# A change to a kernel

A Trainium2 kernel in Tile. Each change is traced through the code before it is run; then its result is given, and at the end why.

## The inputs

From the reference program:

~~~python
D_MODEL = 1024
BATCH = 1
SEQ = 2048
DEPTH = 1
HEAD_DIM = 64
A_Q_HEADS = 8
A_KV_HEADS = 2
A_WINDOW = 128
B_GROUPS = ((128, 1), (512, 4), (2048, 16))
B_HEADS_PER_GROUP = 8
A_WIDTH = A_Q_HEADS * HEAD_DIM
B_WIDTH = B_HEADS_PER_GROUP * HEAD_DIM
N_BRANCHES = 2
N_BUCKETS = 32
MAX_DISTANCE = 1024
REL_HEADS = A_Q_HEADS + len(B_GROUPS) * B_HEADS_PER_GROUP
PROJ_SIZES = (A_WIDTH, A_KV_HEADS * HEAD_DIM, A_KV_HEADS * HEAD_DIM,
              len(B_GROUPS) * B_WIDTH, len(B_GROUPS) * B_WIDTH, len(B_GROUPS) * B_WIDTH,
              A_WIDTH, B_WIDTH, N_BRANCHES * D_MODEL)
IN_WIDTH = sum(PROJ_SIZES)
EPS = 1e-6
NEG_INF = -1e30
kernel_name = "hybrid_gated_window_dilated_attention_block"
_drawn_inputs = setup_inputs
def setup_inputs(seed: int = 0) -> dict:
    key = jax.random.key(seed)
    ks = jax.random.split(key, 16)
    f32 = jnp.float32
    x = jax.random.normal(ks[0], (BATCH, SEQ, D_MODEL), f32)
    norm_gain = 1.0 + 0.02 * jax.random.normal(ks[1], (DEPTH, D_MODEL), f32)
    w_in = jax.random.normal(ks[2], (DEPTH, D_MODEL, IN_WIDTH), f32) * D_MODEL ** -0.5
    q_norm_a = 1.0 + 0.02 * jax.random.normal(ks[3], (DEPTH, HEAD_DIM), f32)
    k_norm_a = 1.0 + 0.02 * jax.random.normal(ks[4], (DEPTH, HEAD_DIM), f32)
    q_norm_b = 1.0 + 0.02 * jax.random.normal(ks[5], (DEPTH, HEAD_DIM), f32)
    k_norm_b = 1.0 + 0.02 * jax.random.normal(ks[6], (DEPTH, HEAD_DIM), f32)
    sink_a = 0.5 * jax.random.normal(ks[7], (DEPTH, A_Q_HEADS), f32)
    rel_bias = 0.5 * jax.random.normal(ks[8], (N_BUCKETS, REL_HEADS), f32)
    w_branch_a = jax.random.normal(ks[9], (DEPTH, A_WIDTH, D_MODEL), f32) * A_WIDTH ** -0.5
    w_branch_b = jax.random.normal(ks[10], (DEPTH, B_WIDTH, D_MODEL), f32) * B_WIDTH ** -0.5
    b_merge = 0.1 * jax.random.normal(ks[11], (DEPTH, N_BRANCHES, D_MODEL), f32)
    w_out = jax.random.normal(ks[12], (DEPTH, D_MODEL, D_MODEL), f32) * D_MODEL ** -0.5
    return {"x": x, "norm_gain": norm_gain, "w_in": w_in, "q_norm_a": q_norm_a,
            "k_norm_a": k_norm_a, "q_norm_b": q_norm_b, "k_norm_b": k_norm_b,
            "sink_a": sink_a, "rel_bias": rel_bias, "w_branch_a": w_branch_a,
            "w_branch_b": w_branch_b, "b_merge": b_merge, "w_out": w_out}
def setup_inputs(seed=0):
    import zlib
    import numpy as np
    out = dict(_drawn_inputs(seed))
    spreads = {}
    factors = {'norm_gain': 8.0,
     'q_norm_a': 8.0,
     'k_norm_a': 8.0,
     'q_norm_b': 8.0,
     'k_norm_b': 8.0,
     'sink_a': 8.0,
     'rel_bias': 3.027,
     'b_merge': 8.0}
    for name, (base, spread) in spreads.items():
        noise = np.random.default_rng([zlib.crc32(name.encode()), seed]).standard_normal(out[name].shape)
        drawn = base * np.exp(spread * noise) if base else spread * noise
        out[name] = jnp.asarray(drawn.astype(out[name].dtype))
    for name, factor in factors.items():
        out[name] = (out[name] * factor).astype(out[name].dtype)
    return out
~~~

## The kernel

This version passes the check below. Parts that the changes do not touch are left out, as marked.

~~~python
from contextlib import ExitStack
import heapq
import numpy as np
import concourse.bass as bass
import concourse.tile as tile
from concourse import mybir
from concourse.masks import make_identity
F32 = mybir.dt.float32
F16 = mybir.dt.float16
I32 = mybir.dt.int32
U16 = mybir.dt.uint16
BF16 = mybir.dt.bfloat16
AF = mybir.ActivationFunctionType
OP = mybir.AluOpType
AX = mybir.AxisListType
PSUM = bass.MemoryType.PSUM
DRAM = bass.MemoryType.DRAM
# ... lines 18 to 20 left out
NCH = D // 128
# ... lines 22 to 25 left out
PSC = 2.0 ** 14
VSC = 2.0 ** -20
SX = 2.0 ** 10
SE = S + 256
DCS = (3, 1, 5, 0, 4, 2, 7)
NG = 6
BCS = (0, 4, 1, 5, 2, 6, 3, 7)
def unit_order():
    us = [("A", 0, 0)]
    for p in range(4):
        us.append(("B", p, 1))
        if p == 0:
            us.append(("A", 1, 0))
        us.append(("B", p, 2))
        us.append(("B", p, 0))
    return us
UNITS = unit_order()
NU = len(UNITS)
NPAIR = 8 * NU
EVAC = (0.015, 0.025, 0.099)
NORM = (0.028, 0.136, 0.32, 0.626, 0.744, 0.904, 0.962, 1.033, 1.118)
LS = 2.887
LAGS = {'A': (-0.21, 0.002, 0.019, 0.144, 0.276, 0.337, 0.417), 'B': (-0.156, -0.001, 0.042, 0.169, 0.19, 0.379, 0.525)}
LV = {'A': 1.111, 'B': 1.829}
OUT = 0.007
B_LAST = 0.763
DRAIN = 0.8
A_MERGE = (0.085, 0.258, 0.51, 0.671, 1.503, 0.761)
B_MERGE = (-0.037, 0.133, 0.333, 0.507, 0.665, 1.053)
Y_PART = (-0.097, 0.483, 0.709, 0.893, 0.943)
Y_DMA = (-0.097, 0.45, 0.55, 1.05, 1.13, 1.2, 1.25)
Y_MAX_DMA = (0.026, 1.4, 1.45)
GATE = (-0.123, -0.064, 0.329)
W_STEP = (0.4, 0.465, 1.9, 0.445, 4.197, 0.146, 0.342)
W_MAX = (3.762, 3.892)
G_PREP = (5.907, 6.882, 7.102, 7.671, 7.712, 7.812, 7.942)
N_PREP = (6.3, 7.15, 7.753)
B_GAP = (0.4, 0.138, 0.231)
Y_FREE = 0.15
G_LATE = {6: 0.2, 9: 0.2, 7: 0.2}
Y_MAX = (0.026, 0.815, 0.839)
Y_MAX_A = (0.026, 1.9, 1.95)
X_LOAD = (15.23, 15.24, 18.98, 18.99, 23.61, 30.1, 23.62, 30.09, 30.58, 30.56, 30.55, 30.57, 33.96, 32.57, 32.55, 34.01)
X_SQ = (18.89, 18.9, 18.99, 19, 24.3, 30.11, 24.51, 30.24, 30.89, 30.62, 30.62, 30.62, 37.13, 44.55, 39.37, 40.39)
X_GROUPS = {(0,): (19.24, 19.72, False), (1,): (19.75, 19.76, False), (2, 3): (19.9, 20.54, False), (4, 5, 6, 7): (30.37, 30.48, False), (8, 9, 10, 11): (30.9, 33.71, False), (12, 13, 14, 15): (44.56, 44.57, False)}
X_PE = {0: (19.73, 'DVE', 19.74, 21.64, 21.65, 19.74, 19.88, 23.62), 1: (19.86, 'DVE', 19.87, 19.88, 21.57, 19.87, 20.18, 23.03), 2: (22.35, 'POOL', 24.76, 25.84, 26.01, 23.48, 25.57, 26.5), 3: (22.91, 'DVE', 23.58, 26.05, 27.83, 24.49, 26.48, 26.92), 4: (30.49, 'DVE', 32.46, 34.41, 34.42, 30.51, 31.01, 32.55), 5: (30.61, 'DVE', 33.39, 33.47, 38.01, 32.03, 32.32, 34.66), 6: (30.49, 'DVE', 34.23, 35.31, 36.43, 37.5, 37.74, 39.35), 7: (30.49, 'DVE', 30.88, 30.89, 31.06, 31.89, 32.12, 35.04), 10: (36.95, 'POOL', 41.96, 45.01, 49.86, 38.74, 45.56, 45.57), 13: (44.58, 'POOL', 50.78, 53.44, 61.29, 48.12, 64.82, 66.98)}
X_DMA = {8: (37.42, 37.43, 43.39, 43.4), 9: (36.06, 36.07, 39.46, 46.11), 11: (34.85, 36.01, 38.39, 38.4), 12: (45.91, 47.44, 48.36, 51.17), 14: (48.63, 56.1, 63.34, 63.35), 15: (46.56, 62.9, 60.99, 62.9)}
X_GN = 18.97
X_G = {0: [(18.9, 19.5), (18.98, 19.51), (18.99, 19.52), 20.36, 21.01, (22.18, 21.66), (24.66, 24.75)], 1: [(22.79, 23.6), (24.47, 23.69), (24.48, 24.31), 24.64, 24.67, (25.93, 25.62), (26.36, 26.13)], 2: [(34.02, 34.03), (37.02, 41.25), (44.25, 45.42), 47.43, 64.83, (67.54, 81.0), (67.55, 81.01)]}
X_W = {'ld': [32.56, 33.99, 33.97, 33.98], 'wg': [37.1, 37.13, 48.78, 36.57], 'ws': [47.23, 63.91, 63.05, 53.79], 'wsum': 66.92, 'wp': 67.32, 'wh': [71.31, 71.02, 67.33, 67.96], 'wl': [74.9, 77.74, 79.0, 70.09]}
X_BANK = {(0, 0): 's', (0, 1): 's', (1, 0): 's', (1, 1): 'pv', (2, 1): 'pv', (3, 0): 's', (3, 1): 'pv', (2, 0): 's', (4, 1): 's', (7, 0): 'pv', (7, 1): 'pv', (5, 1): 's', (4, 0): 's', (5, 0): 'pv', (6, 0): 's', (6, 1): 's', (10, 1): 's', (10, 0): 'pv', (13, 1): 's', (13, 0): 'pv'}
X_MM = ((24.96, 0, 0, (0,)), (26.37, 1, 0, (0,)), (28.74, 0, 0, (1,)), (34.42, 1, 0, (1,)), (40.35, 0, 1, (0, 1)), (40.36, 1, 1, (0, 1)), (53.58, 0, 2, (0, 1)), (63.4, 1, 2, (0, 1)), (73.93, 0, 3, (0, 1)), (74.84, 1, 3, (0, 1)))
X_EV = {(0, 0): (33.0, 34.18), (0, 1): (35.07, 38.26), (1, 0): (45.63, 45.64), (1, 1): (55.06, 62.89), (2, 0): (66.33, 66.34), (2, 1): (65.75, 65.76), (3, 0): (77.45, 77.47), (3, 1): (77.29, 86.83)}
X_WARM = ((6.01, 46), (19.8, 14), (20.47, 25))
# ... lines 80 to 93 stand in the diff
T_W = (0.3, 5.5, 1.1, 8.5, 0.9, 15.6, 16.1, 17.0, 0.9, 0.8)
T_B = (20.0, 6.5, 1.55, 0.8)
T_BR = (7.0, 0.95, 20.0, 9.0, 34.0)
T_A = (0.3, 0.2, 1.5, 0.8, 1.2)
T_M = (16.0, 14.0, 2.0, 2.0, 1.0)
T_OUT = (0.1, 0.1, 1.431, 2.0)
FILLS = ((2, None, (2, 2, 4, 5)), (3, 0, (8, 9, 10, 12)), (4, 1, (17, 18, 20, 21)), (5, 2, (24, 25, 26, 28)), (6, 4, (40, 41, 42, 44)), (9, 7, (64, 65, 66, 68)), (7, 10, (88, 89, 90, 92)), (8, 13, (116, 116, 118, 118)))
XT_BUFS = 14
RING = 576
KQ_COPY = 0.45
V_SLOTS = 12
PT_BUFS = 4
N_BIAS_A = 384
N_BIAS_B = 256
def block_kernel(tc, x, w_units, w_gate, w_mrg, w_brn, w_out, w_bra, gain, qkg, sink, bias_a, bias_b, b_merge, out):
    nc = tc.nc
    V = nc.vector
    A = nc.scalar
    G = nc.gpsimd
    T = nc.tensor
    es = ExitStack()
    cst = es.enter_context(tc.tile_pool(name="cst", bufs=1))
    xs = ExitStack()
    xp = xs.enter_context(tc.tile_pool(name="xp", bufs=1, side="right"))
    wp = es.enter_context(tc.tile_pool(name="wp", bufs=2))
    us = es.enter_context(tc.tile_pool(name="us", bufs=1))
    pj_p = es.enter_context(tc.tile_pool(name="pj", bufs=2, space=PSUM))
    main = ExitStack()
    sm = main.enter_context(tc.tile_pool(name="sm", bufs=2))
    ubuf = us.tile([128, 192], F32, name="ubuf")
    ucount = [0]
    def ucol():
        ucount[0] += 1
        return ubuf[:, ucount[0] - 1:ucount[0]]
    dr = es.enter_context(tc.tile_pool(name="dr", bufs=1, space=DRAM))
    done = set()
    idf = cst.tile([128, 128], F32, name="idf")
    make_identity(nc, idf[:])
    ones = cst.tile([128, 128], F32, name="ones")
    V.memset(ones[:], 1.0)
    XH = xp.tile([128, NCH, SE], F16, name="XH")
    XL = xp.tile([128, NCH, SE], F16, name="XL")
    gn = cst.tile([128, NCH], F32, name="gn")
    def pow2(mx, name):
        m = sm.tile([128, 1], F32, name="pw_m")
        V.tensor_scalar(m[:], mx, 2.0 ** -14, None, OP.max)
        p = sm.tile([128, 1], F32, name="pw_p")
        V.tensor_scalar(p[:].bitcast(I32), m[:].bitcast(I32), 0x7F800000, None, OP.bitwise_and)
        r = sm.tile([128, 1], F32, name="pw_r")
        V.reciprocal(r[:], p[:])
        s = ucol()
        inv = ucol()
        V.tensor_scalar(s[:], r[:], 2.0 ** 14, None, OP.mult)
        V.tensor_scalar(inv[:], p[:], 2.0 ** -14, None, OP.mult)
        return s, inv
    wtiles, wgs = {}, {}
    def raw_tile():
        return wp.tile([128, NCH, 384], F32, name="wraw", bufs=1)
    def w_load(u, parts=(0, 1, 2, 3)):
        if u not in wtiles:
            wtiles[u] = [raw_tile()]
# ... lines 155 to 188 left out
    def w_square(u, i):
        raw = wtiles[u][0]
        if len(wtiles[u]) == 1:
            wtiles[u] += [wp.tile([128, NCH, 384], F16, name="wh"), wp.tile([128, NCH, 384], F16, name="wl"),
# ... lines 193 to 221 left out
    def w_lo(u, i):
# ... lines 223 to 230 left out
        done.add(("w", u, i))
        if all(("w", u, k) in done for k in range(4)):
            done.add(("w", u))
# ... lines 234 to 269 left out
    zd = [dr.tile([2, S, 132], F32, name=f"zd{p}") for p in range(4)]
    ytd = [dr.tile([128, S], F32, name=f"ytd{c}") for c in range(8)]
    gtd = [dr.tile([128, S], F32, name=f"gtd{c}") for c in range(8)]
    mgd = {k: dr.tile([128, S], F32, name=f"mgd{k}") for k in range(16)}
    xsd = [dr.tile([128, 4, 4, 2, 512], F16, name=f"xsd{p}") for p in range(2)]
    sx = us.tile([128, 7, 2, 512], F16, name="sx")
# ... lines 276 to 284 left out
    def tproj(ps, wh, wl, c0, q, nch=NCH, XHt=XH, XLt=XL, ch0=0):
        for f in tproj_list(ps, wh, wl, c0, q, nch, XHt, XLt, ch0):
            f()
    def tproj_list(ps, wh, wl, c0, q, nch=NCH, XHt=XH, XLt=XL, ch0=0):
# ... lines 289 to 309 left out
    def g_square(c, i=None):
        if len(gw[c]) == 1:
            pool = gp if c > 1 else sp0
            bufs = 1 if c > 1 else 2
            gw[c] += [pool.tile([128, NCH, 128], F16, name="gh", bufs=bufs),
                      pool.tile([128, NCH, 128], F16, name="gl", bufs=bufs),
# ... lines 316 to 335 left out
    def g_lo(c, i=None):
# ... lines 337 to 339 left out
        done.add(("g", c, i))
        if i is None or all(("g", c, k) in done for k in range(2)):
            done.add(("g", c))
    def g_step(c, q):
        assert ("g", c) in done
# ... lines 345 to 348 left out
    def gate_steps(ps, c, q, ih, m):
# ... lines 350 to 360 left out
        def store():
            d = gtd[c] if m is None else mgd[m]
            nc.sync.dma_start(out=d[:, 512 * q:512 * q + 512], in_=th[0][:])
            done.add(("gt", c, q))
        return tanh, gate, store
    heap, seq = [], [0]
    def at(t, f, *args):
        seq[0] += 1
        heapq.heappush(heap, (t, seq[0], f, args))
# ... lines 370 to 374 left out
    def chain(steps):
        steps = sorted(steps, key=lambda e: e[0])
        done = [0]
        def go(k):
            if done[0] < k or steps[k][1](*steps[k][2:]) is False:
                at(now[0] + .04, go, k)
            else:
                done[0] = k + 1
        for k, e in enumerate(steps):
# ... lines 384 to 404 left out
    def x_square(t):
# ... lines 406 to 408 left out
        jk = sp0.tile([128, D], F16, name="jk")
# ... lines 410 to 421 left out
    def x_scale(t, engine):
        if engine == "ACT":
            A.activation(xts[t][:], xts[t][:], AF.Copy, scale=x_norm(t))
        elif engine == "POOL":
# ... lines 426 to 429 left out
    def x_hi_rows(t):
        xhs[t] = [sp0.tile([128, D], F16, name="xrow", bufs=4)[:], xts[t][:, :D // 2].bitcast(F16)]
# ... lines 432 to 434 left out
    def x_turn_rows(t, k):
        nc.sync.dma_start_transpose(out=(XH, XL)[k][:, :, 128 * t:128 * t + 128], in_=xhs[t][k])
        done.add(("x", t, k))
# ... lines 438 to 443 left out
    def x_hi(t, h):
        A.activation(XH[:, 4 * h:4 * h + 4, 128 * t:128 * t + 128], xps[t, h], AF.Copy)
    def x_lo(t, h):
        ts = slice(128 * t, 128 * t + 128)
        V.tensor_tensor(XL[:, 4 * h:4 * h + 4, ts], xps[t, h], XH[:, 4 * h:4 * h + 4, ts], OP.subtract)
        done.add(("x", t, h))
# ... lines 450 to 465 left out
    def warm(n):
        ps = pj_p.tile([128, 512], F32, name="pj")
        v = ones[:].bitcast(F16)
# ... lines 469 to 478 left out
    for t, (b, engine, *steps) in X_PE.items():
        at(b, x_scale, t, engine)
        for k, d in enumerate(steps):
# ... lines 482 to 487 left out
    for t in range(2):
        for k in range(2):
            at(X_END[0] + 1.2 * (2 * t + k), x_again, t, (XH, XL)[k])
# ... lines 491 to 507 left out
    for pos, c, q, halves in X_MM:
# ... lines 509 to 512 left out
        assert ("g", c) in done and all(("x", t, h) in done for i in halves for t in (4 * q + 2 * i, 4 * q + 2 * i + 1) for h in range(2))
        n = 256 * len(halves)
        o = 256 * halves[0]
        mm = [(ch, w, X) for ch in range(NCH) for w, X in ((0, XH), (0, XL), (1, XH))]
        for k, (ch, w, X) in enumerate(mm):
# ... lines 518 to 530 left out
    class Unit:
        def __init__(self, u):
            self.kind, self.idx, self.g = UNITS[u]
            self.u = u
            assert ("w", u) in done
# ... lines 536 to 545 left out
            self.v, self.kq, self.t, self.done = {}, {}, {}, {}
# ... lines 547 to 580 left out
    def subset(X, un, r, c):
        o = (128 * c or S // un.d) - 64 if un.shift else 128 * c
        return xclass((XH, XL)[X], un.g, r)[:, :, o:o + 128]
    ring = wk.tile([128, 6, 2 * RING], F16, name="kq", bufs=1)
    blocks = [0]
    vring = wk.tile([128, V_SLOTS, 2, 130], F16, name="vt", bufs=1)
    vfree = list(range(V_SLOTS))
    G.memset(vring[:, :, :, HD:HD + 1], 2.0 ** -14)
    class Pair:
# ... lines 590 to 593 left out
        def matmuls(self, i):
# ... lines 595 to 597 left out
            h, lo = subset(0, un, r, c), subset(1, un, r, c)
            for ch in range(NCH):
                for lhs, rhs in ((h, un.wh), (h, un.wl), (lo, un.wh)):
# ... lines 601 to 604 left out
        def plan(self, e):
# ... lines 606 to 608 left out
            steps = (self.square, self.stats, self.newton, self.scale, self.gain, self.hi, self.lo, self.swap, self.turn)
# ... lines 610 to 630 left out
        def square(self):
            n = 2 * self.nh * HD
            self.sp = wk.tile([128, 2, 6, 2, HD], F16, name="spl")
# ... lines 634 to 654 left out
        def hi(self):
# ... lines 656 to 658 left out
        def lo(self):
# ... lines 660 to 665 left out
        def turn(self):
            un = self.un
            for i, (r, c) in enumerate(self.subsets):
# ... lines 669 to 675 left out
        def edge(self, r, c, o):
# ... lines 677 to 680 left out
            elif un.n == 4:
                A.activation(ring[:, :, o + 512:o + 576], ring[:, :, o:o + 64], AF.Copy)
                un.kq[r, 4] = ring, o + 512
            else:
                first = wk.tile([128, 6, 64], F16, name="kq0", bufs=1)
# ... lines 686 to 689 left out
    class Item:
        def __init__(self, un, r, i, h0):
# ... lines 692 to 698 left out
            elif n == 1:
# ... lines 700 to 709 left out
        def plan(self, s):
            un = self.un
            steps = (self.room, self.logits, self.maxima, self.exps, self.hi, self.lo, self.turn)
# ... lines 713 to 770 left out
        def hi(self):
            n = 2 * len(self.segs)
            self.sp = wk.tile([128, 1536], F16, name="p2", bufs=3)[:, :256 * n]
            A.activation(self.sp[:, :128 * n], self.pr, AF.Copy, scale=PSC)
        def lo(self):
            n = 2 * len(self.segs)
            V.scalar_tensor_tensor(self.sp[:, 128 * n:], self.pr, PSC, self.sp[:, :128 * n], OP.mult, OP.subtract)
        def turn(self):
            n = 2 * len(self.segs)
            pt = wk.tile([128, 1536], F16, name="pt16", bufs=PT_BUFS)[:, :256 * n]
# ... lines 781 to 783 left out
        def values(self):
            un, n = self.un, len(self.segs)
            self.po = pv_p.tile([128, 2, 72], F32, name="pv")
            for j in range(2):
                vh = 0 if un.kind == "A" else j
                for k, (p, c0, w) in enumerate(((self.ph, 0, HD + 1), (self.ph, 66, HD), (self.pl, 0, HD + 1))):
                    for s, key in enumerate(self.segs):
# ... lines 791 to 796 left out
        def z_load(self):
            un, q = self.un, self.i // 2
            assert all(("z", un.idx, g, r, i) in done for g in (1, 2) for r in range(DIL[g]) for i in range(16 // DIL[g]))
# ... lines 800 to 804 left out
        def out(self, T0):
# ... lines 806 to 813 left out
            elif un.g == 0:
# ... lines 815 to 821 left out
        def z_store(self):
# ... lines 823 to 826 left out
            done.add(("z", un.idx, un.g, self.r, self.i))
    class YPart:
        def __init__(self, chunk, q, y):
            self.chunk, self.q, self.y = chunk, q, y
        def load(self):
            assert ("gt", self.chunk, self.q) in done
# ... lines 833 to 951 left out
    def window(u):
        v = raw_tile()[:].rearrange("p a b -> p (a b)")
# ... lines 954 to 969 left out
    def mg_step(q, k):
        ps = pj_p.tile([128, 512], F32, name="pj")
        assert ("w", NU) in done
# ... lines 973 to 979 left out
                      (t + W_STEP[2] + W_STEP[3] * i, w_square, u + 1, i),
                      (t + W_STEP[4] + W_STEP[3] * i, w_hi, u + 1, i),
                      (t + W_STEP[4] + W_STEP[5] + W_STEP[3] * i, w_lo, u + 1, i)]
        chain(steps + [(t + d, f, u + 1) for d, f in zip(W_MAX, (w_sum, w_pow))])
    for c, u, slots in FILLS:
        for q, k in enumerate(slots):
            fill.setdefault(k, []).append((g_step, c, q))
        if c == 2:
            continue
        t = 8 * u
        at(t + G_PREP[0] - .01, window, u)
        for i in range(2):
            at(t + G_PREP[0] + B_GAP[1] * i, lambda u=u, c=c, i=i: g_load(c, pre[u][0], (i,)))
        chain([(t + G_PREP[1] + .1 * i, g_gain, c, i) for i in range(2)]
              + [(t + d, f, c) for d, f in zip(G_PREP[2:6] + (G_PREP[6] + G_LATE.get(c, 0),), (g_square, g_sum, g_pow, g_hi, g_lo))])
    for k in range(8):
        u = 3 + k
        t = 8 * u
        if all(w != u for _, w, _ in FILLS):
            at(t + G_PREP[0] - .01, window, u)
        for j in range(4):
            at(t + N_PREP[0] + B_GAP[2] * j, piece_load, u, k, j)
        for half in range(2):
            at(t + N_PREP[1 + half], piece_square, u, k, half)
    chain([(98.0, piece_sum), (98.3, piece_pow)])
    for q in range(4):
        fill.setdefault(NPAIR + q, []).extend((mg_step, q, k) for k in range(2))
    def x_sums(ts, p, c):
        v1, v2, v3, v4 = (sx[:, i].rearrange("p a b -> p (a b)").bitcast(F32) for i in range(4))
        def whole(o, ch, tok):
            tok += 512 * p
            V.tensor_tensor(o, XH[:, ch, tok:tok + 512], XL[:, ch, tok:tok + 512], OP.add)
        def hi(v, i):
            A.activation(sx[:, 4 + i % 3, 0], v, AF.Copy, scale=X_SC[i])
        def lo(v, i):
            V.scalar_tensor_tensor(sx[:, 4 + i % 3, 1], v, X_SC[i], sx[:, 4 + i % 3, 0], OP.mult, OP.subtract)
            at(now[0] + X_SUM[1], store, i)
        def store(i):
            nc.sync.dma_start(out=xsd[p][:, i, c], in_=sx[:, 4 + i % 3])
            done.add(("xs", p, i, c))
        steps = ((whole, v1, c, 1024), (whole, v2, c + 4, 1024), (V.tensor_tensor, v2, v1, v2, OP.add), (hi, v2, 0),
                 (whole, v3, c, 0), (V.tensor_tensor, v1, v3, v1, OP.subtract), (lo, v2, 0), (hi, v1, 2),
                 (V.tensor_tensor, v3, v2, v3, OP.subtract), (hi, v3, 1), (whole, v4, c + 4, 0), (lo, v1, 2),
                 (V.tensor_tensor, v4, v4, v3, OP.subtract), (lo, v3, 1), (hi, v4, 3), (lo, v4, 3))
        for k, (f, *args) in enumerate(steps):
            at(ts[k], f, *args)
    def spread(n, parts):
        total = sum(b - a for a, b in parts)
        out = []
        for k in range(n):
            d = total * k / n
            for a, b in parts:
                if d < b - a:
                    out.append(a + d)
# ... lines 1034 to 1039 stand in the diff
    un, nxt = None, 0.0
    t = 0
    while t < NPAIR or heap or any(k >= t for k in fill):
        u, j = divmod(t, 8)
        steps = [(f, args) for f, *args in fill.pop(t, [])]
        if u < NU:
            if j == 0:
                un = Unit(u)
                at(t + .02, un.bias_load)
                at(t + .6, un.scales)
                at(t + .9, un.bias_scale)
            subs = [divmod(2 * j + i, un.n) for i in range(2)]
            pair = Pair(un, subs)
            e = [t + 3.9 / (7.8 + 5.2 * len(steps)), t + 7.8 / (7.8 + 5.2 * len(steps))]
            pair.plan(e)
            new = [(r, b) for r, c in subs for b in ([c - 1] if c else []) + ([c] if c == un.n - 1 else [])]
            items = [Item(un, r, b, h0) for r, b in new for h0 in ((0, 2) if un.kind == "A" else (0,))]
            for it in items:
                step = .25 if un.kind == "A" else .5
                nxt = max(nxt, t + LS)
                it.plan(nxt)
                nxt += step
            streams = [(e[0] - t, pair.matmuls, 0, None), (e[1] - e[0], pair.matmuls, 1, None)]
        else:
            streams = []
        streams += [(5.2 / (7.8 * (u < NU) + 5.2 * len(steps)), f, None, args) for f, args in steps]
        pos = t
        for share, f, i, args in streams:
            until(pos)
            if args is None:
                mm, after = f(i), ()
            else:
                mm, after = f(*args)
            for k, m in enumerate(mm):
                until(pos + share * k / len(mm))
                m()
            pos += share
            for k, a in enumerate(after):
                at(pos + GATE[k], a)
        until(t + .999)
        if t == NPAIR - 2:
            V.tensor_scalar(imh[:], wtiles[NU][2][:], 0.5 / SX, None, OP.mult)
        t += 1
    main.close()
    sm = es.enter_context(tc.tile_pool(name="sms", bufs=2))
    fin = ExitStack()
    ps_p = fin.enter_context(tc.tile_pool(name="fps", bufs=6, space=PSUM))
    taken = [0]
    def bank():
        taken[0] += 1
        return (pj_p if taken[0] % 8 in (0, 7) else ps_p).tile([128, 512], F32, name="pj" if taken[0] % 8 in (0, 7) else "fps")
    held[1] = False
    norm_bank[0] = bank
    wtp = fin.enter_context(tc.tile_pool(name="wt", bufs=1))
    wt = [wtp.tile([128, 7, 4, 512], F16, name=f"wt{k}") for k in range(2)]
    f1s = ExitStack()
    y0 = f1s.enter_context(tc.tile_pool(name="y0", bufs=1))
    yq = f1s.enter_context(tc.tile_pool(name="yq", bufs=4))
    f1 = ExitStack()
    fg = f1.enter_context(tc.tile_pool(name="f1", bufs=2))
    YS = {}
    (sa, ia), (sb, ib), (so, io) = (scales[k] for k in "abo")
    clock = [0.0]
    def job(us, mm):
        until(clock[0])
        for k, m in enumerate(mm):
            until(clock[0] + us * k / len(mm))
            m()
        clock[0] += us
        return clock[0]
    ygs, ypool = {}, [(fg, 2, "fg")]
    def y_load(c, q):
        ygs[c, q] = ypool[0][0].tile([128, 512], F32, name=ypool[0][2], bufs=ypool[0][1])[:]
        nc.sync.dma_start(out=ygs[c, q], in_=ytd[c][:, 512 * q:512 * q + 512])
    def y_hi(c, q):
        A.activation(YS[q][0][:, c, :], ygs[c, q], AF.Copy, scale=ys[c][:])
    def y_lo(c, q):
        V.scalar_tensor_tensor(YS[q][1][:, c, :], ygs[c, q], ys[c][:], YS[q][0][:, c, :], OP.mult, OP.subtract)
        done.add(("y", c, q))
    def y_part(t, q, ahead, early=None, loaded=0):
        for c in range(8):
            d = T_Y[7] if q == 2 else T_Y[8] if q == 3 else T_Y[2]
            b = t + d * c
            if c >= loaded:
                at(max(t - (T_Y[3] if early is None else early), b - ahead * d) + .001 * c, y_load, c, q)
            at(b, y_hi, c, q)
            at(b + T_Y[1], y_lo, c, q)
    rho, invb = [ucol() for _ in range(8)], []
    bnd, inv_m, rmx, i_o, so4 = (ucol() for _ in range(5))
# ... lines 1129 to 1135 stand in the diff
                tt(mi, mi if c else yi[4 * k], yi[4 * k + c + 1], OP.max)
                yield
            V.reciprocal(rm[:], mi[:])
            yield
            tt(rm, rm, s, OP.mult)
            tt(iv, mi, inv, OP.mult)
            yield
            for c in range(4 * k, 4 * k + 4):
                tt(rho[c], rm, yi[c], OP.mult)
            invb.append(iv)
        tt(bnd, invb[0], invb[1], OP.add)
        tt(inv_m, invb[0], invb[1], OP.max)
        yield
        V.tensor_scalar(bnd[:], bnd[:], 2.0 ** 31, None, OP.mult)
        V.reciprocal(rmx[:], inv_m[:])
        yield
        s_m, i_m = pow2(bnd[:], "m")
        for c in range(8):
            V.tensor_scalar(rho[c][:], rho[c][:], invb[c // 4][:], rmx[:], OP.mult, OP.mult)
        V.tensor_scalar(inv_m[:], inv_m[:], s_m[:], 0.125, OP.mult, OP.mult)
        V.tensor_scalar(i_o[:], i_m[:], io[:], 16.0, OP.mult, OP.mult)
    def run(steps):
        if next(steps, run) is not run:
            at(now[0] + T_R[1], run, steps)
# ... lines 1160 to 1174 stand in the diff
        bw["out", j] = rv
    def b_blocks(t0, j):
# ... lines 1177 to 1187 stand in the diff
        nc.sync.dma_start(out=raw[:, :, :n], in_=w_brn[i][:, :, 384 - n:])
        bw[i] = [raw[:, :, :n]]
        if i:
            br_tiles(i)
    def br_tiles(i):
        n = 384 if i < 2 else 256
        bw[i] += [wp.tile([128, NCH, n], F16, name=k) if i < 2 else f2b.tile([128, NCH, n], F16, name=k, bufs=1)
                                   for k in ("wh", "wl")]
    def br_split(i, c):
        raw, wh, wl = bw[i]
        A.activation(wh[:, c, :], raw[:, c, :], AF.Copy, scale=rho[c][:])
        V.scalar_tensor_tensor(wl[:, c, :], raw[:, c, :], rho[c][:], wh[:, c, :], OP.mult, OP.subtract)
        if c == 7:
            done.add(("br", i))
    def br_prep(t, i):
        at(t, br_load, i)
        for c in range(8):
            at(t + T_BR[0] + T_BR[1] * c, br_split, i, c)
    ims = {}
    def prep(t, u):
        sq = [(t + T_W[0], w_load, u), (t + T_W[5], w_sum, u), (t + T_W[6], w_pow, u)]
        for i in range(4):
            sq += [(t + T_W[1] + T_W[2] * i, w_gain, u, i), (t + T_W[3] + T_W[4] * i, w_square, u, i),
                   (t + T_W[7] + T_W[8] * i, w_hi, u, i), (t + T_W[7] + T_W[8] * i + T_W[9], w_lo, u, i)]
        chain(sq)
    sidx = {S1: 0, S2: 1, S3: 2, S4: 3}
# ... lines 1214 to 1220 stand in the diff
            return [sx[:, m - 2 if i else 6, k, :] for k in range(2)]
# ... lines 1222 to 1234 stand in the diff
        o = 512 * p + (1024 if b == A22 else 0)
        return [X[:, c + (0 if b == A11 else 4), o:o + 512] for X in (XH, XL)]
    tw = {}
    def w_sums(t, n):
        u = NU + 1 + n
        def begin():
            raw, s, inv, wh, wl = wtiles[u]
            q4, q16 = ucol(), ucol()
            V.tensor_scalar(q4[:], s[:], 0.25, None, OP.mult)
            V.tensor_scalar(q16[:], s[:], 0.0625, None, OP.mult)
            if n < 4:
                t2 = [yq.tile([128, 512], F32, name="yq")[:].bitcast(F16).rearrange("p (b c d) -> p b c d", b=2, c=4) for _ in range(2)]
            else:
                o = S + 128 * (n - 4)
                t2 = [X[:, :, o:o + 128].rearrange("p (b c) d -> p b c d", b=2) for X in (XH, XL)]
            b11, b12, b21, b22 = (raw[:, 4 * i:4 * i + 4, 128 * j:128 * j + 128] for i in range(2) for j in range(2))
            o1, o3, o2, o4 = b11, b12, b22, b21
            for k, (b, o, x, y) in enumerate(((T1, o1, b12, b11), (T3, o3, b22, b12), (T2, o2, b22, o1), (N4, o4, b21, o2))):
                h, l = ([w[:, 4 * k:4 * k + 4, 256:384] for w in (wh, wl)] if k < 2 else [t2[i][:, k - 2] for i in range(2)])
                tw[n, b] = h, l
                q = q16 if b == N4 else q4
                def low(h=h, l=l, o=o, b=b, q=q):
                    V.scalar_tensor_tensor(l, o, q[:], h, OP.mult, OP.subtract)
                    done.add(("tw", n, b))
                at(now[0] + T_S[3] * k, lambda o=o, x=x, y=y: V.tensor_tensor(o, x, y, OP.subtract))
                at(now[0] + T_S[3] * k + T_S[4], lambda h=h, o=o, q=q: A.activation(h, o, AF.Copy, scale=q[:]))
                at(now[0] + T_S[3] * k + T_S[5], low)
        at(t, begin)
    def gate_group(n, p):
        dc, u = DCS[n + 1], NU + 1 + n
        raw, s, inv, wh, wl = wtiles[u]
        if n not in ims:
            ims[n] = ucol(), ucol()
            for k in range(2):
                V.tensor_scalar(ims[n][k][:], inv[:], (8.0 if k else 0.5) / SX, None, OP.mult)
        def tile_(z):
            return fg.tile([128, 512], F32, name="f" + z)[:]
        def weight(bl, ch):
            if bl in (T1, T2, T3, N4):
                assert ("tw", n, bl) in done, (n, bl)
                return [w[:, ch, :] for w in tw[n, bl]]
            assert ("w", u) in done
            i, j = {B11: (0, 0), B21: (4, 0), B22: (4, 1)}[bl]
            return [w[:, i + ch, 128 * j:128 * j + 128] for w in (wh, wl)]
        def products(ps, x, bl, first):
            mm = []
            for ch in range(4):
                for k, w in ((0, 0), (1, 0), (0, 1)):
                    i = len(mm)
                    mm.append(lambda ch=ch, k=k, w=w, i=i: T.matmul(
                        ps[:], lhsT=weight(bl, ch)[w], rhs=xblock(x, ch, p)[k], start=(first and i == 0), stop=(i == 11), skip_group_check=not first))
            return mm
        def gate(o, v, k, q, late, first=False):
            at(now[0] + late, lambda: A.activation(o, v, AF.Tanh, bias=bmh[:, 8 * k + dc:8 * k + dc + 1], scale=ims[n][0 if first else 1][:]))
            at(now[0] + late + T_S[6], lambda: nc.sync.dma_start(out=mgd[2 * dc + k][:, 512 * (q + p):512 * (q + p) + 512], in_=o))
        v = {}
        def one(ps):
            v["a"] = tile_("a")
            A.activation(v["a"], ps[:], AF.Copy, scale=0.0625)
        def two(ps):
            gate(tile_("d"), ps[:], 0, 0, 0, True)
        def plus(o, w, ps):
            if o not in v:
                v[o] = tile_(o)
            V.tensor_tensor(v[o], ps[:], v[w], OP.add)
        def done_(o, w, k, q):
            def f(ps):
                plus(o, w, ps)
                gate(v[o], v[o], k, q, T_S[8])
            return f
        banks = {}
        steps = [("x", A11, B11, one), ("y", S2, T2, lambda ps: plus("c", "a", ps)), ("x", A12, B21, two),
                 ("y", S3, T3, lambda ps: plus("d", "a", ps)), ("z", S1, T1, done_("d", "d", 1, 2)),
                 ("y", A22, N4, done_("a", "a", 0, 2)), ("z", S4, B22, done_("c", "c", 1, 0))]
        if n == 0:
            steps[1:3] = steps[2:0:-1]
        for z, x, bl, f in steps:
            first = z not in banks
            if first:
                banks[z] = bank()
            ps = banks[z]
# ... lines 1316 to 1325 stand in the diff
        if n:
            prep(t + b, NU + 1 + n)
    for j, b, d in T_O:
        at(t + b, b_load, j)
        at(t + d, b_blocks, t + d, j)
    at(t + T_G[0], br_load, 0)
    at(t + T_G[1] - .1, br_tiles, 0)
    for c in range(8):
        at(t + T_G[1] + .95 * c, br_split, 0, c)
    def y_ahead(c):
        ygs[c, 2] = yq.tile([128, 512], F32, name="yq")[:]
        nc.sync.dma_start(out=ygs[c, 2], in_=ytd[c][:, 1024:1536])
    for c in range(4):
        at(t + T_H[0] + T_H[1] * c, y_ahead, c)
    def y_tiles():
        YS[0] = [y0.tile([128, 8, 512], F16, name=f"Y0{k}") for k in range(2)]
    at(t + T_G[2], y_tiles)
    y_part(t + T_G[3], 0, 2, 0.9)
    for n in range(NG):
        for _ in zip(gate_group(n, 0), gate_group(n, 1)):
            pass
    until(clock[0] + T_GATE[0] + T_S[8] + T_S[6] + .05)
    f1.close()
    xs.close()
    f2b = f1s.enter_context(tc.tile_pool(name="f2b", bufs=2))
    rs = ExitStack()
    f2 = rs.enter_context(tc.tile_pool(name="f2", bufs=2, side="right"))
    yp = rs.enter_context(tc.tile_pool(name="yp", bufs=1, side="right"))
    rs2 = ExitStack()
    yp2 = rs2.enter_context(tc.tile_pool(name="yp2", bufs=1, side="right"))
    yp3 = rs2.enter_context(tc.tile_pool(name="yp3", bufs=1, side="right"))
    ypool[0] = yp3, 5, "yg"
    for q, pool in ((1, yp), (2, yp2)):
        YS[q] = [pool.tile([128, 8, 512], F16, name=f"Y{q}{k}") for k in range(2)]
    gates, kept = {}, {}
    def a_blocks(t0, ch, qp):
        a11, a21, a12, a22 = kept[ch, qp], kept[ch, qp + 2], kept[ch + 4, qp], kept[ch + 4, qp + 2]
        t = f2.tile([128, 512], F32, name="ms", bufs=1)[:]
        def store(mm, b):
            nc.sync.dma_start(out=mtd[qp][:, :, b, ch].rearrange("g p k t -> p g (k t)"),
                              in_=mm[:].rearrange("p g k t -> p g (k t)"))
            done.add(("m", qp, ch, b))
        def put(b, v):
            mm = f2.tile([128, 4, 2, 128], F16, name="mm", bufs=4)
            hi, lo = split(mm[:, :, 0, :], mm[:, :, 1, :], v.rearrange("p (g t) -> p g t", g=4), inv_m)
            hi()
            yield
            lo()
            at(now[0] + T_A[4], store, mm, b)
            yield
        V.tensor_tensor(t, a21, a22, OP.add)
        after = {1: (a21, a11, a21, OP.subtract), 2: (t, t, a11, OP.subtract), 4: (a12, a12, t, OP.subtract)}
        for i, (b, v) in enumerate(((A11, a11), (S1, t), (A22, a22), (A12, a12), (S3, a21), (S2, t), (S4, a12))):
            b0 = t0 + T_A[1] + T_A[2] * i
            def begin(i=i, b=b, v=v, b0=b0):
                p = put(b, v)
                next(p)
                at(b0 + T_A[3], next, p)
                if i in after:
                    o, x, y, op = after[i]
                    at(b0 + T_A[3] + .05, lambda: V.tensor_tensor(o, x, y, op))
            at(b0, begin)
    def m_load(pool, g, bufs):
        assert all(("m", g // 4, ch, b) in done for ch in range(4) for b in range(7))
        ms[g] = pool.tile([128, 7, 4, 2, 128], F16, name="M", bufs=bufs)
        nc.sync.dma_start(out=ms[g][:], in_=mtd[g // 4][g % 4])
    def gate_load(dc, q):
        for k in range(2):
            gates[dc, q, k] = g = (f2.tile([128, 512], F32, name="kp", bufs=9) if k == 0 else
                                   f2b.tile([128, 512], F32, name="fg1", bufs=3))
            nc.sync.dma_start(out=g[:], in_=mgd[2 * dc + k][:, 512 * q:512 * q + 512])
    def branch_pair(i, dc, q):
        set_, col = (i // 3, i % 3) if i < 6 else (2, i - 6)
        assert ("br", set_) in done and all(("y", c, q) in done for c in range(8))
        for k in range(2):
            ps = bank()
            def product(ps=ps, k=k):
                g = gates[dc, q, k]
                V.scalar_tensor_tensor(g[:], g[:], 1.0, ps[:], OP.add, OP.mult)
            e = job(2.6, tproj_list(ps, *bw[set_][1:3], 128 * col, 0, 4, YS[q][0], YS[q][1], 4 * k))
            at(e + T_GATE[1], product)
        def merge():
            m = gates[dc, q, 0]
            G.tensor_tensor(m[:], m[:], gates[dc, q, 1][:], OP.add)
            kept[dc, q] = m[:]
        at(e + T_GATE[2], merge)
        return e
    steps = [(0, 0), (1, 0), (2, 0), (0, 2), (1, 2), (3, 0), (2, 2), (3, 2)] + [(i, q) for p in (4, 6) for q in (0, 2) for i in (p, p + 1)]
    steps += [(i, q) for p in (0, 4) for q in (1, 3) for i in range(p, p + 4)]
    t = clock[0]
    for k in range(3):
        at(t + T_H[2] + T_Y[9] * k, gate_load, BCS[steps[k][0]], steps[k][1])
# ... lines 1418 to 1425 stand in the diff
        e = branch_pair(i, BCS[i], q)
        if k + 3 < len(steps):
            at(e + T_GATE[3], gate_load, BCS[steps[k + 3][0]], steps[k + 3][1])
        p = (i // 2, q % 2)
        left[p] = left.get(p, 0) + 1
        if left[p] == 4:
            at(e + T_GATE[2] + T_A[0], lambda t0=e + T_GATE[2] + T_A[0], ch=BCS[i] % 4, qp=q % 2: a_blocks(t0, ch, qp))
        if k == 11:
            ypool[0] = yq, 4, "yq"
            for c in range(4):
                at(clock[0] + T_Y[10] + .5 * c, y_load, c, 3)
        if k == 13:
            YS[3] = [y0.tile([128, 8, 512], F16, name=f"Y0{j}") for j in range(2)]
            y_part(clock[0] + T_Y[6], 3, 4, loaded=4)
        if k == 15:
            until(clock[0])
            rs2.close()
            mp_ = rs.enter_context(tc.tile_pool(name="mp", bufs=1, side="right"))
            for g in range(2):
                at(clock[0] + T_M[0] + T_M[1] * g, m_load, mp_, g, 2)
    until(clock[0] + T_GATE[2] + .05)
    f1s.close()
    f3 = fin.enter_context(tc.tile_pool(name="f3", bufs=2))
    xr = {}
    def x_load2(g):
        for i in range(2):
            for h in range(2):
                xr[g, i, h] = f3.tile([128, 512], F32, name=f"xr{i}{h}")
                nc.sync.dma_start(out=xr[g, i, h][:], in_=x[128 * g + 1024 * i:128 * g + 1024 * i + 128,
                                                            512 * h:512 * h + 512])
    def product_list(ps, a, b, m, cols=slice(0, 512)):
        mm = []
        for ch in range(4):
            for k, w in ((0, 0), (0, 1), (1, 0)):
                i = len(mm)
                mm.append(lambda ch=ch, k=k, w=w, i=i: T.matmul(
                    ps[:, :cols.stop - cols.start], lhsT=m[:, a, ch, k, :], rhs=wt[w][:, b, ch, cols], start=(i == 0), stop=(i == 11)))
        return mm
    def group(g):
        assert all(("b", j, b) in done for j in range(4) for b in range(7))
        x11, x12, x21, x22 = (xr[g, i, h] for i in range(2) for h in range(2))
        p1, u2 = (wp.tile([128, 512], F32, name=k) for k in ("wh", "wl"))
        p5, u3 = (f3.tile([128, 512], F32, name=f"pr{i}", bufs=1) for i in range(2))
        def copy(p, ps):
            A.activation(p[:], ps[:], AF.Copy, scale=i_o[:])
        def plus(o, ps, v):
            V.scalar_tensor_tensor(o[:], ps[:], i_o[:], v[:], OP.mult, OP.add)
        def add(o, v):
            G.tensor_tensor(o[:], o[:], v[:], OP.add)
        def store(i, h):
            nc.sync.dma_start(out=out[128 * g + 1024 * i:128 * g + 1024 * i + 128, 512 * h:512 * h + 512],
                              in_=xr[g, i, h][:])
        later = ((A11, B11, lambda ps: (copy(p1, ps), add(x11, p1))),
# ... lines 1479 to 1566 left out
~~~

## The check

Each version is built for the chip and then run in the instruction-level simulator with its race detector on. The run must end, and the outputs must be finite and agree with the reference within bounds. A version can fail by a data race, a semaphore race, a deadlock, NaN or inf, wrong values, a read of memory that it has not written, or a refusal by the build. The simulator fills memory that was never written with NaN and refuses most reads of bytes that still belong to an earlier tile. Tile gives a tile its slot at its first write; tiles of one tag take their slots in the order in which the code first writes them, while other ready work may be reordered; a deadlock over slots is found when the kernel is built. The race detector takes semaphore waits and drains, with what follows from them, as order. Queue order serves between TensorE's matmuls and transposes, except in the row-tile case below; on another engine it does not order a compute instruction's write after an earlier compute instruction's read, whatever the distance. It also counts as data races, when nothing orders them, two engines on one PSUM bank and 32-partition quadrant, reads included; two matmuls from different row tiles of one tiling mode into one bank and quadrant; and two Pool instructions in which different Q7 cores both read or both write the same 16 partitions, the cores being counted from each operand's start partition. A wait on an engine's compute instruction covers its earlier compute instructions. Most reads of SBUF or PSUM bytes last written under another tensor's name are refused, padding included.

## Change 1, to the kernel above

~~~diff
--- before.py
+++ after.py
@@ -80,14 +80,14 @@
 X_END = (68.1, 71.1, 75.1)
 X_TH = 1.2
 X_SC = (0.25, 0.25, 0.25, 0.0625)
-X_SUM = ((5, 16), (19, 33), (44, 59), (68, 83), (93, 104)), 0.2
+X_SUM = ((3, 14.5), (19, 33), (48, 60.5), (71.5, 84.5), (97, 108)), 0.35, 109.0
 T_Y = (2.0, 0.8, 1.6, 1.5, 4.0, 26.0, 0.5, 1.3, 2.1, 1.6, 2.0)
 T_P = ((0, 0.0, 0.03), (1, 7.0, 31.0), (2, 37.5, 60.5), (3, 69.4, 92.4), (4, 105.8, 128.8), (5, 142.2, 165.2))
-T_O = ((0, 60.0, 68.0), (1, 95.0, 103.0), (2, 196.0, 204.0))
-T_OB = (58.0, 66.0)
+T_O = ((2, 38.0, 48.0), (3, 68.0, 80.0), (0, 104.0, 116.0), (1, 140.0, 152.0))
+T_OB = ((2, 40.0), (3, 50.0))
 T_G = (173.0, 183.0, 193.0, 194.5)
 T_R = (60.0, 1.2)
-T_X = ((1, 0.0), (2, 2.0), (0, 14.0), (3, 22.0))
+T_X = ((1, 1, 0.0), (2, 0, 0.02), (2, 1, 0.04), (0, 0, 0.06), (0, 1, 4.0), (3, 0, 14.0), (3, 1, 15.0))
 T_S = (2.0, 11.0, 0.85, 1.6, 0.75, 1.5, 0.9, 1.3, 0.8)
 T_H = (176.0, 2.0, 0.02)
 T_GATE = (0.1, 0.1, 0.9, 1.0, 1.0)
@@ -1034,6 +1034,11 @@
                     break
                 d -= b - a
         return out
+    def xs_early():
+        for o, p, i, c, n in ((0, 0, 1, 0, 4), (4, 1, 2, 2, 2), (6, 1, 0, 3, 1)):
+            assert all(("xs", p, i, c + k) in done for k in range(n))
+            nc.sync.dma_start(out=sx[:, o:o + n], in_=xsd[p][:, i, c:c + n])
+    at(X_SUM[2], xs_early)
     times = spread(128, X_SUM[0])
     for k in range(8):
         x_sums(times[16 * k:16 * k + 16], k // 4, k % 4)
@@ -1129,7 +1134,6 @@
     def tail_scales():
         def tt(*a):
             V.tensor_tensor(*(v[:] for v in a[:-1]), a[-1])
-        V.tensor_scalar(so4[:], so[:], 0.25, None, OP.mult)
         for k, (s, inv) in enumerate(((sa, ia), (sb, ib))):
             mi, rm, iv = ucol(), ucol(), ucol()
             for c in range(3):
@@ -1160,15 +1164,13 @@
     A11, A12, A22, S1, S2, S3, S4 = range(7)
     B11, B21, B22, T1, T2, T3, N4 = range(7)
     mtd = [dr.tile([4, 128, 7, 4, 2, 128], F16, name=f"mtd{k}") for k in range(2)]
+    wod = [dr.tile([128, 2, 7, 512], F16, name=f"wod{k}") for k in range(2)]
     bw, ms = {}, {}
     def split(hi, lo, v, scale):
         return (lambda: A.activation(hi, v, AF.Copy, scale=scale[:]),
                 lambda: V.scalar_tensor_tensor(lo, v, scale[:], hi, OP.mult, OP.subtract))
     def b_load(j):
-        if j < 3:
-            rv = sx[:, :4].rearrange("p a b c -> p a (b c)").bitcast(F32)
-        else:
-            rv = raw_tile()[:].rearrange("p a b -> p (a b)")[:, :2048].rearrange("p (a b) -> p a b", b=512)
+        rv = rawb[:]
         for i in range(2):
             for h in range(2):
                 nc.sync.dma_start(out=rv[:, 2 * i + h, :], in_=w_out[h, :, 4 * i + j, :])
@@ -1177,11 +1179,17 @@
         b11, b12, b21, b22 = (bw["out", j][:, k, :] for k in range(4))
         sub = {0: (b11, b12, b11), 1: (b12, b22, b12), 3: (b22, b22, b11), 5: (b21, b21, b22)}
         for i, (b, v) in enumerate(((B11, b11), (B22, b22), (B21, b21), (T1, b11), (T3, b12), (T2, b22), (N4, b21))):
-            hi, lo = split(wt[0][:, b, j, :], wt[1][:, b, j, :], v, so4)
+            hi, lo = split(wt[0][:, b, j % 2, :], wt[1][:, b, j % 2, :], v, so4)
             at(t0 + T_B[2] * i, hi)
             at(t0 + T_B[2] * i + T_B[3], lambda lo=lo, b=b: (lo(), done.add(("b", j, b))))
             if i in sub:
                 at(t0 + T_B[2] * i + T_B[3] + .05, lambda o=sub[i]: V.tensor_tensor(*o, OP.subtract))
+        if j > 1:
+            for k in range(2):
+                at(t0 + T_B[2] * 6 + T_B[3] + 2 + .1 * k, lambda k=k: nc.sync.dma_start(out=wod[j - 2][:, k], in_=wt[k][:, :, j - 2, :]))
+    def b_back(j):
+        for k in range(2):
+            nc.sync.dma_start(out=wt[k][:, :, j, :], in_=wod[j - 2][:, k])
     def br_load(i):
         raw = raw_tile()
         n = 384 if i < 2 else 256
@@ -1214,7 +1222,7 @@
     def xsum(p, i, c):
         m = 4 * p + c
         if i == 1:
-            return [s2[p][:, k, c, :] for k in range(2)]
+            return [sx[:, c, k, :] if p == 0 else s2[:, k, c, :] for k in range(2)]
         if i == 3:
             return [X[:, c, 1024 + 512 * p:1536 + 512 * p] for X in (XH, XL)]
         if i == 2 and m > 5 or i == 0 and m > 6:
@@ -1222,13 +1230,15 @@
         return [wt[k][:, m, 2 if i else 3, :] for k in range(2)]
     def xs_load(p, i):
         assert all(("xs", p, i, c) in done for c in range(4))
-        if i == 1:
-            for k in range(2):
-                nc.sync.dma_start(out=s2[p][:, k], in_=xsd[p][:, i, :, k])
-            return
-        for c in range(4):
-            for k, v in enumerate(xsum(p, i, c)):
-                nc.sync.dma_start(out=v, in_=xsd[p][:, i, c, k])
+        n = 4 if p == 0 or i == 3 else 2 if i == 2 else 3
+        for k in range(2):
+            if i == 1:
+                v = s2[:, k]
+            elif i == 3:
+                v = (XH, XL)[k][:, :4, 1024 + 512 * p:1536 + 512 * p]
+            else:
+                v = wt[k][:, 4 * p:4 * p + n, 2 if i else 3, :]
+            nc.sync.dma_start(out=v, in_=xsd[p][:, i, :n if i != 1 else 4, k])
     def xblock(b, c, p):
         if b in sidx:
             return xsum(p, sidx[b], c)
@@ -1316,10 +1326,11 @@
             at(job(2.6, products(ps, x, bl, first)) + T_GATE[0], f, ps)
             yield
     t = t0 = clock[0]
-    s2 = [y0.tile([128, 2, 4, 512], F16, name=f"Y0{p}") for p in range(2)]
-    for i, d in T_X:
-        for p in range(2):
-            at(t + d + .01 * p, xs_load, p, i)
+    rawb = y0.tile([128, 4, 512], F32, name="Y00")
+    s2 = y0.tile([128, 2, 4, 512], F16, name="Y01")
+    for i, p, d in T_X:
+        at(t + d, xs_load, p, i)
+    at(t + 20, lambda: V.tensor_scalar(so4[:], so[:], 0.25, None, OP.mult))
     at(t + T_R[0], run, tail_scales())
     for n, b, d in T_P:
         w_sums(t + d, n)
@@ -1418,8 +1429,8 @@
     y_part(t + T_Y[4], 2, 6, T_Y[4] - .01, 4)
     br_prep(t + T_BR[3], 1)
     br_prep(t + T_BR[4], 2)
-    at(t + T_OB[0], b_load, 3)
-    at(t + T_OB[1], b_blocks, t + T_OB[1], 3)
+    for j, d in T_OB:
+        at(t + d, b_back, j)
     y_part(t + T_Y[5], 1, 5)
     left = {}
     for k, (i, q) in enumerate(steps):
~~~

### Trace

1. Hunks in order.
 - Constants: `X_SUM` gets new windows, store lag 0.35 and a third entry 109.0. `T_O`, `T_OB` and `T_X` get new times and tuple forms.
 - `xs_early` is added: three DMAs from `xsd` into `sx[:, 0:4]`, `sx[:, 4:6]` and `sx[:, 6:7]`.
 - The `so4` scaling leaves `tail_scales` and is issued at `t + 20`.
 - `wod`, two DRAM tiles [128, 2, 7, 512] F16, is added. `b_load` reads into `rawb`.
 - `b_blocks` writes `wt` slot `j % 2` and, for j of 2 and 3, stores it to `wod`. `b_back` loads it back.
 - `xsum` and `xs_load`: S2 of half 0 sits in `sx`, S2 of half 1 in one `s2`, and the loads are merged over c.
 - `s2` (two tiles) becomes `rawb` (tag Y00) and `s2` (tag Y01). The later phase calls `b_back` twice.

2. `X_SUM` windows. Lengths are 11.5, 14, 12.5, 13 and 11, total 62, so the step is 0.484. The last entry, k = 127, is at 61.516; less 51 and plus 97 gives 107.516, and its store follows at 107.87. Can a store fall after the next `hi` on its slot? Slots are 4 + i % 3. `lo(v2,0)` is k = 6, store at 6 steps + 0.35, and slot 4 is rewritten by `hi(v4,3)` at k = 14. `lo(v4,3)` at k = 15 precedes the next `hi(v2,0)` by four steps, 1.94. Slot 5 (lo at 13, next hi at 25) and slot 6 (lo at 11, next hi at 23) have more room. Closed.

3. `xs_early` at 109.0 follows 107.87, so its asserts hold. Main time reaches NPAIR = 112 plus fills, and the loop runs while the heap is nonempty, so it is issued. Shapes: `xsd[p][:, i, c:c + n]` is [128, n, 2, 512], as is `sx[:, o:o + n]`. The views v1 to v4 on `sx[:, 0:4]` are last used at k = 127, before it in program order. The SBUF accesses are all to one tile `sx`, and `xsd` is a tracked DRAM tile, so the write after read and the DRAM read after write receive waits.

4. Does the placement match the reads? S2 is i = 1: p = 0 reads `sx[:, c, k, :]`, filled from (p 0, i 1, c 0..3). For i = 2, m = 6 and 7 read `sx[:, m - 2]`, slots 4 and 5, filled from (p 1, i 2, c 2..3). For i = 0, m = 7 reads slot 6, filled from (p 1, i 0, c 3). The second-to-last axis is hi/lo in both. All match.

5. Does anything overwrite `sx` during the tail? The old writer was `rv = sx[:, :4]...` in `b_load`, now removed. `xs_load` no longer writes `sx`: for p = 1 it takes n = 2 for i = 2 and n = 3 for i = 0. No printed line of the tail writes it.

6. `xs_load` shapes. i = 1: `s2[:, k]` [128, 4, 512] from `xsd[p][:, 1, :4, k]`. i = 2, p = 1: `wt[k][:, 4:6, 2, :]`, [128, 2, 512]. i = 0, p = 1: `wt[k][:, 4:7, 3, :]`, inside the axis of 7. p = 0: rows 0:4. i = 3: `[:, :4, 1024 + 512p : 1536 + 512p]`, which A22 does not use, as it reads chunks c + 4. `xsum` reads `wt[k][:, m, 2 if i else 3, :]`: equal.

7. Is each block loaded before its first read? Group 0 swaps steps 1 and 2: A11 0 to 5.2, A12 to 10.4, S2 to 15.6, S3 to 20.8, S1 to 26, A22 to 31.2, S4 to 36.4. Loads: (1,1) 0.0, (2,0) 0.02, (2,1) 0.04, (0,0) 0.06, (0,1) 4.0, (3,0) 14, (3,1) 15. (1,0) is absent from `T_X` but came through `xs_early`. All are issued first.

8. Can b blocks collide with the sums in `wt`? `j % 2` gives slots 0 and 1 only; the sums use 2 and 3. Trips in `T_O` order: j = 2 load 38, blocks 48 to 58.1, stores 60.1 and 60.2 from slot 0. j = 3 load 68, blocks 80 to 90.1, stores 92.1 from slot 1. j = 0 load 104, blocks 116 to slot 0. j = 1 load 140, blocks 152 to 162.1 to slot 1. Each store is issued after the last `lo` (offset 9.3 + 0.8, store 12.1) and before the overwriting pass. The overwrite after a DMA read is a tracked dependence. The seven b values cover all of `wt[k][:, :, slot, :]`, so `wod` is wholly written.

9. `rawb`: [4, 512] F32, 8192 bytes, same as the `Y0` tiles of [8, 512] F16. The four DMAs for (i, h) write rows 0 to 3, the full tile, under that name. Next reload after blocks: 68 against 58.1, 104 against 90.1, 140 against 126.1. The in-place subtractions fall within their own pass.

10. Tag slots. Y00 order: `rawb`, `YS[0][0]`, `YS[3][0]`. Y01: `s2`, `YS[0][1]`, `YS[3][1]`. Is `s2` read after the first write of `YS[0][1]`, which could block for ever? Group 5 starts at 70 × 2.6 = 182; its S2 pair runs 187.2 to 192.4. The first `y_lo` is at 194.5 + 0.8 = 195.3. `rawb` ends near 162, and `y_hi` starts at 194.5. Closed by a margin of 2.9 for `s2`.

11. `so4`: written at 20, first read at 48 by `b_blocks` of j = 2. Its source `so` is unpacked from `scales` before the tail. The `ucol` count is unchanged, since only the computation moved.

12. `b_back` at +40 and +50 of the branch phase: 24 branch pairs at 5.2 last about 125, so it is issued before `group`. It writes `wt[k][:, :, 2 or 3, :]` from `wod[j - 2][:, k]`, [128, 7, 512] each. The last readers of the sums are gate matmuls already issued. The flags ("b", 2, b) are set early, at the first writing, so the assert in `group` does not cover the reload; the program position does. The Trainium skill's DMA page says a DMA reading another's bytes needs its completion semaphore; `wod` is a tracked DRAM tile, so that wait is generated.

13. Legality: the new transfers run on `nc.sync` without cast, F16 to F16 and F32 to F32, in SBUF or DRAM only, partition on dim 0. The skill's rule that later SBUF dims stay in a partition holds. No PSUM access or bank changes.

14. Weighing: no fault is found in the printed lines. The riskiest new access is the reuse of `wt` slots 0 and 1 through `wod`, closed by the stores at 60.1 and 92.1 before the writes at 116 and 152 and by the reloads into slots 2 and 3 after the gates. Second is `sx` held from 109 to the gate end, closed by the removal of its use in `b_load`. What remains is the chance of an unseen user of `sx`. The forecast is a pass.

Verdict before the run: it passes the check (chance of passing: 86 in 100).

### Result

The version passed the check. It also gave the right result on a Trainium2 chip.

## Why change 1 passed

A near version read memory that it had not written, or went out of bounds:

~~~text
RuntimeError: Attempt to read data for sbuf tensor ubuf_73 (id: 6) accessed memory that's uninitialized
~~~

From that version to this one:

~~~diff
--- before.py
+++ after.py
@@ -1135,5 +1135,4 @@
         def tt(*a):
             V.tensor_tensor(*(v[:] for v in a[:-1]), a[-1])
-        V.tensor_scalar(so4[:], so[:], 0.25, None, OP.mult)
         for k, (s, inv) in enumerate(((sa, ia), (sb, ib))):
             mi, rm, iv = ucol(), ucol(), ucol()
@@ -1332,4 +1331,5 @@
     for i, p, d in T_X:
         at(t + d, xs_load, p, i)
+    at(t + 20, lambda: V.tensor_scalar(so4[:], so[:], 0.25, None, OP.mult))
     at(t + T_R[0], run, tail_scales())
     for n, b, d in T_P:
~~~

The easiest place to break was the scale column `so4`. `T_O` now begins with `(2, 38.0, 48.0)`, so `b_blocks` for j = 2 issues its first `hi`, `split(..., v, so4)`, at 48. `tail_scales` still starts at `T_R[0]` = 60.0. In the older kernel the first `b_blocks` came at 68, behind the `so4` write at 60, and that order protected it.

The version keeps the order with `at(t + 20, lambda: V.tensor_scalar(so4[:], so[:], 0.25, None, OP.mult))`: written at 20, read from 48. `so` is unpacked from `scales` before that.

The near version differs only in leaving this line inside `tail_scales`, so the read at 48 precedes the write at 60 in program order. Its message names `ubuf_73` as uninitialized. `so4` comes from `ucol()`, a column of `ubuf`, and the two versions differ only in where it is written, so it is the column read; the message itself names neither column nor instruction.

The rule, from the check and the message: most reads of SBUF or PSUM, a scale column's included, need an earlier write in program order, because generated waits can order a read only after a write already issued. What the near version does on a chip is not run.

The trace in hindsight. The forecast was right. Step 11 decided it: "written at 20, first read at 48". It did not note that `tail_scales` runs at 60, so it never said why the move was needed, and step 14 ranked the `wt` slots above it as the riskiest place.

Step 12 is false: "24 branch pairs at 5.2 last about 125". `steps` holds 8 + 8 + 16 = 32 pairs, lasting 166.4; both `b_back` calls, at 40 and 50, still fall before `group`.

The pass settles in the simulator the open doubts over an unseen user of `sx`, the `wod` round trip and the reuse of tags `Y00` and `Y01`; the chip run gave the right result too.

To carry over. When a schedule change moves a consumer earlier, compare its new first-read time with the issue time of every scalar it takes, including scales computed in a separate routine such as `tail_scales`.
